# A change to a kernel

A Trainium2 kernel in raw Bass. Each change is traced through the code before it is run; then its result is given, and at the end why.

## The inputs

From the reference program:

~~~python
D_MODEL = 1024
BATCH = 1
SEQ = 256
DEPTH = 1
D_MIX = D_MODEL
GLA_HEADS = 4
GLA_HEAD_V = (D_MIX // 2) // GLA_HEADS
GLA_HEAD_K = GLA_HEAD_V // 2
GLA_GATE_RANK = 16
GLA_GATE_TAU = 16.0
GLA_CHUNK = 64
MOBA_HEADS = 4
MOBA_HEAD_DIM = (D_MIX - GLA_HEADS * GLA_HEAD_V) // MOBA_HEADS
MOBA_BLOCK = 256
MOBA_TOPK = 3
MOBA_QUERY_GROUP = 8
ROPE_THETA = 10000.0
D_FF = -(-8 * D_MODEL // (3 * 256)) * 256
EPS = 1e-6
GLA_QK = GLA_HEADS * GLA_HEAD_K
GLA_V = GLA_HEADS * GLA_HEAD_V
MOBA_W = MOBA_HEADS * MOBA_HEAD_DIM
IN_SIZES = (GLA_QK, GLA_QK, GLA_V, GLA_V, GLA_GATE_RANK, MOBA_W, MOBA_W, MOBA_W)
IN_OFFSETS = tuple(int(o) for o in np.cumsum((0,) + IN_SIZES))
D_IN_PROJ = IN_OFFSETS[-1]
kernel_name = "hymba_gla_moba_hybrid_block"
_drawn_inputs = setup_inputs
def setup_inputs(seed: int = 0) -> dict:
    key = jax.random.key(seed)
    ks = jax.random.split(key, 16)
    f32 = jnp.float32
    nrm = lambda k, shape, fan: jax.random.normal(k, shape, f32) * (fan ** -0.5)
    gain = lambda k, shape: 1.0 + 0.02 * jax.random.normal(k, shape, f32)
    x = jax.random.normal(ks[0], (BATCH, SEQ, D_MODEL), f32)
    offsets = jax.random.randint(ks[1], (BATCH, 1), 0, 1024, dtype=jnp.int32)
    positions = (offsets + jnp.arange(SEQ, dtype=jnp.int32)[None, :]).astype(jnp.int32)
    return {
        "x": x,
        "positions": positions,
        "norm1_gain": gain(ks[2], (DEPTH, D_MODEL)),
        "w_in": nrm(ks[3], (DEPTH, D_MODEL, D_IN_PROJ), D_MODEL),
        "w_gate_up": nrm(ks[4], (DEPTH, GLA_GATE_RANK, GLA_QK), GLA_GATE_RANK),
        "b_gate": 0.1 * jax.random.normal(ks[5], (DEPTH, GLA_QK), f32),
        "gla_out_gain": gain(ks[6], (DEPTH, GLA_HEAD_V)),
        "moba_out_gain": gain(ks[7], (DEPTH, MOBA_HEAD_DIM)),
        "w_out": nrm(ks[8], (DEPTH, D_MIX, D_MODEL), D_MIX),
        "norm2_gain": gain(ks[9], (DEPTH, D_MODEL)),
        "w_ffn_gate": nrm(ks[10], (DEPTH, D_MODEL, D_FF), D_MODEL),
        "w_ffn_up": nrm(ks[11], (DEPTH, D_MODEL, D_FF), D_MODEL),
        "w_ffn_down": nrm(ks[12], (DEPTH, D_FF, D_MODEL), D_FF),
        "final_norm_gain": gain(ks[13], (D_MODEL,)),
    }
def setup_inputs(seed=0):
    import zlib
    import numpy as np
    out = dict(_drawn_inputs(seed))
    spreads = {}
    factors = {'b_gate': 3.565,
     'gla_out_gain': 7.518,
     'moba_out_gain': 4.533,
     'norm2_gain': 4.757,
     'final_norm_gain': 2.75}
    for name, (base, spread) in spreads.items():
        noise = np.random.default_rng([zlib.crc32(name.encode()), seed]).standard_normal(out[name].shape)
        drawn = base * np.exp(spread * noise) if base else spread * noise
        out[name] = __import__('jax').numpy.asarray(drawn.astype(out[name].dtype))
    for name, factor in factors.items():
        out[name] = (out[name] * factor).astype(out[name].dtype)
    return out
~~~

## The kernel

This version passes the check below. Parts that the changes do not touch are left out, as marked.

~~~python
from contextlib import ExitStack
import numpy as np
import concourse.bass as bass
from concourse import mybir
P = 128
SEQ, D = 256, 1024
T = SEQ // P
KC = D // P
HEADS = 4
DV = 128
DK = 64
PAIRS = HEADS // 2
# ... lines 13 to 17 left out
HALF = DV // 2
# ... lines 19 to 25 left out
UNIT = 2048
RAW, RING = 3, 6
# ... lines 28 to 32 left out
LOW_COPIES = [P, KC, P // (2 * RANK), RANK]
# ... lines 34 to 49 left out
NORM1_ROW, NORM2_ROW, GLA_ROW, MOBA_ROW, GAIN_ROWS = 0, KC, 2 * KC, 2 * KC + 1, 2 * KC + 2
# ... lines 51 to 63 left out
def build_block(nc, x, positions, norm1_gain, w_in, w_gate_up, b_gate, gla_out_gain, moba_out_gain,
# ... lines 65 to 69 left out
    with ExitStack() as ctx:
        def sb(name, shape, dt=f32):
            return ctx.enter_context(nc.sbuf_tensor(name, [P, *shape], dt))
        def sem(name):
            return ctx.enter_context(nc.semaphore(name))
        acc = ctx.enter_context(nc.psum_tensor("acc", [P, 4, 512], f32))
        aux = ctx.enter_context(nc.psum_tensor("aux", [P, 4, 512], f32))
        raw = sb("raw", [RAW, UNIT])
        w_hi = sb("w_hi", [RING, UNIT], f32r)
        w_lo = sb("w_lo", [RING, UNIT], f32r)
        x_sb = sb("x_sb", [T, D])
        aT_hi = sb("aT_hi", [KC, SEQ], f32r)
        aT_lo = sb("aT_lo", [KC, SEQ], f32r)
        pT_hi = sb("pT_hi", [2, SEQ], f32r)
        pT_lo = sb("pT_lo", [2, SEQ], f32r)
        ident = sb("ident", [P])
        tri_mid = sb("tri_mid", [P], f32r)
        tri_cum = sb("tri_cum", [P], f32r)
        tri_rest = sb("tri_rest", [P], f32r)
        gla_mask = sb("gla_mask", [P])
        causal = sb("causal", [2 * P])
        half_pi = sb("half_pi", [1])
        one = sb("one", [1])
        minus_half = sb("minus_half", [2 * HEADS])
        gains = sb("gains", [GAIN_ROWS])
        low_raw = sb("low_raw", [KC, RANK])
        w_up = sb("w_up", [QK])
        pos_f = sb("pos_f", [T])
        cos_t = sb("cos_t", [T, HALF])
        sin_t = sb("sin_t", [T, HALF])
        ss = sb("ss", [2, T])
        ss_f = sb("ss_f", [len(X3_PARTS)])
        ms_f = sb("ms_f", [len(X3_PARTS)])
        ms = sb("ms", [3, T])
        rstd = sb("rstd", [3, T])
        ss_h = sb("ss_h", [2, 2 * HEADS])
        ms_h = sb("ms_h", [2, 2 * HEADS])
        l2_h = sb("l2_h", [2 * HEADS])
        rstd_h = sb("rstd_h", [2, 2 * HEADS])
        lowT = sb("lowT", [SEQ])
        glaT = sb("glaT", [GLA_TILES, P])
        state = sb("state", [HEADS, DV])
        row_max = sb("row_max", [2 * HEADS])
        neg_max = sb("neg_max", [2 * HEADS])
        row_sum = sb("row_sum", [2 * HEADS])
        gv = sb("gv", [T, W])
        mv = sb("mv", [T, W])
        reuse_a = sb("reuse_a", [1024])
        reuse_b = sb("reuse_b", [1024])
        reuse_c = sb("reuse_c", [1536])
        reuse_d = sb("reuse_d", [1024])
        reuse_e = sb("reuse_e", [2048])
        reuse_f = sb("reuse_f", [2048])
        gate_bias = mv[:, 0, W - QK:W]
        rot_tmp = mv[:, :, 0:HEADS * HALF].rearrange("p t (h d) -> p t h d", h=HEADS)
        low_w = w_hi[:, RING - 1, 0:KC * P].rearrange("p (k r w n) -> p k r w n", k=KC, w=2, n=RANK)
        turns_hi = w_lo[:, RING - 2, 0:P]
        pos_i = reuse_c[0:T, 0:P].bitcast(i32)
        pos_rows = reuse_c[0:T, P:2 * P]
# ... lines 129 to 135 stand in the diff
        gqk = reuse_a[:, :].rearrange("p (t n) -> p t n", t=T)
        o_gla = reuse_a[:, :].rearrange("p (t h v) -> p t h v", t=T, h=HEADS)
        soft = reuse_b[:, 0:512].rearrange("p (t n) -> p t n", t=T)
        log_a = reuse_b[:, 512:1024].rearrange("p (t n) -> p t n", t=T)
        log_hi = pT_hi[:, :, :].rearrange("p k s -> p (k s)")
        log_lo = pT_lo[:, :, :].rearrange("p k s -> p (k s)")
        a_gla = reuse_b[:, :].rearrange("p (t h s) -> p t h s", t=T, h=HEADS)
        q_mid, k_mid = (reuse_c[:, 512 * i:512 * i + 512].rearrange("p (t n) -> p t n", t=T) for i in range(2))
        q_cum, k_end = (reuse_c[:, 1024 + QK * i:1024 + QK * (i + 1)] for i in range(2))
        gla_rows = reuse_c[:, 0:GLA_TILES * P].rearrange("p (n c i) -> p c n i", c=QUADS, i=SQUARE)
        gla_squares = reuse_f[:, 0:GLA_TILES * P].rearrange("p (c n i) -> p c n i", c=QUADS, i=SQUARE)
        squares = reuse_c[:, 0:1024]
        silu_g = reuse_c[:, 0:512].rearrange("p (t n) -> p t n", t=T)
        hiddenT = reuse_c[:, 1024:1536]
        hidden = reuse_c[:, 512:1024].rearrange("p (t n) -> p t n", t=T)
        out_sb = reuse_e[:, :].rearrange("p (t n) -> p t n", t=T)
        gla_headsT = reuse_b[:, :].rearrange("p (t h s) -> p t h s", t=T, h=HEADS)
        head_squares_sb = reuse_c[:, 0:1024].rearrange("p (t c h i) -> p t c h i", t=T, c=QUADS, i=SQUARE)
        m_raw = reuse_d[:, :].rearrange("p (t h d) -> p t h d", t=T, h=HEADS)
        o_moba = m_raw
        m_flat = reuse_d[:, :].rearrange("p (t n) -> p t n", t=T)
        m_rot = reuse_e[:, :].rearrange("p (w t h d) -> p w t h d", w=2, t=T, h=HEADS)
        s_0 = reuse_e[:, 0:512].rearrange("p (h k) -> p h k", h=HEADS)
        s_1 = reuse_e[:, 512:1536].rearrange("p (h k) -> p h k", h=HEADS)
        m_columns = reuse_a[:, :].rearrange("p (c n i) -> p c n i", c=QUADS, i=SQUARE)
        mT_q = reuse_f[:, 0:1024].rearrange("p (t h s) -> p t h s", t=T, h=HEADS)
        mT_k = reuse_f[:, 1024:2048].rearrange("p (h s) -> p h s", h=HEADS)
        m_rows = reuse_e[:, 0:1024].rearrange("p (n c i) -> p c n i", c=QUADS, i=SQUARE)
        m_squares = reuse_c[:, 0:1024].rearrange("p (c n i) -> p c n i", c=QUADS, i=SQUARE)
        probT = reuse_f[:, 0:1536].rearrange("p (b h q) -> p b h q", b=3, h=HEADS)
        silu_r = reuse_f[:, 0:1024].rearrange("p (t h v) -> p t h v", t=T, h=HEADS)
        x2T_left = reuse_b[:, :].rearrange("p (t k s) -> p t k s", t=T, k=4)
        x2_squares = reuse_d[:, :].rearrange("p (t c k i) -> p t c k i", t=T, c=QUADS, i=SQUARE)
        ang, turns, turns_lo, sin_arg = (reuse_e[:, n * T * HALF:(n + 1) * T * HALF] for n in range(4))
        x_loaded = [sem(f"x_loaded_{t}") for t in range(T)]
        rows_loaded = sem("rows_loaded")
        norm1_loaded = sem("norm1_loaded")
# ... lines 173 to 179 stand in the diff
        pos_loaded = sem("pos_loaded")
        freq_loaded = sem("freq_loaded")
        pos_cast = sem("pos_cast")
        pos_in_psum = sem("pos_in_psum")
        pos_ready = sem("pos_ready")
        freq_in_psum = sem("freq_in_psum")
        freq_ready = sem("freq_ready")
        gain_f_loaded = sem("gain_f_loaded")
        raw_loaded = [sem(f"raw_loaded_{s}") for s in range(RAW)]
        out_stored = sem("out_stored")
        consts_built = sem("consts_built")
        ident_built = sem("ident_built")
        pool_seq = sem("pool_seq")
        act_seq = sem("act_seq")
        dve_seq = sem("dve_seq")
        gains_in_psum = sem("gains_in_psum")
        gains_ready = sem("gains_ready")
        xT_in_psum = sem("xT_in_psum")
        xT_hi_ready = sem("xT_hi_ready")
        xT_lo_ready = sem("xT_lo_ready")
        first_hi_ready = sem("first_hi_ready")
        first_lo_ready = sem("first_lo_ready")
        low_hi_ready = sem("low_hi_ready")
        low_lo_ready = sem("low_lo_ready")
        low_in_psum = sem("low_in_psum")
        hi_ready = sem("hi_ready")
        lo_ready = sem("lo_ready")
        unit_used = sem("unit_used")
        ss_ready = sem("ss_ready")
        rstd_ready = sem("rstd_ready")
        rstd_h_ready = sem("rstd_h_ready")
        ms_h_ready = sem("ms_h_ready")
        angles_ready = sem("angles_ready")
        sin_ready = sem("sin_ready")
        tile0_in_psum = sem("tile0_in_psum")
        block_ready = sem("block_ready")
        rotated = sem("rotated")
        lowT_ready = sem("lowT_ready")
        logits_in_psum = sem("logits_in_psum")
        logits_ready = sem("logits_ready")
        soft_ready = sem("soft_ready")
        log_a_ready = sem("log_a_ready")
        cum_in_psum = sem("cum_in_psum")
        cum_exp_ready = sem("cum_exp_ready")
        gla_ops_ready = sem("gla_ops_ready")
        gla_squares_ready = sem("gla_squares_ready")
        glaT_ready = sem("glaT_ready")
        m_squares_ready = sem("m_squares_ready")
        m_moved_out = sem("m_moved_out")
        m_columns_back = sem("m_columns_back")
        mT_q_ready = sem("mT_q_ready")
        mT_in_psum = sem("mT_in_psum")
        mT_by_act = sem("mT_by_act")
        mT_by_dve = sem("mT_by_dve")
        a_zeroed = sem("a_zeroed")
        a_in_psum = sem("a_in_psum")
        a_ready = sem("a_ready")
        scores_in_psum = sem("scores_in_psum")
        max_ready = sem("max_ready")
# ... lines 239 to 285 left out
        def _(sp):
# ... lines 287 to 291 left out
            for n in range(KC):
# ... lines 293 to 318 left out
            for row, n_rows, src in ((NORM2_ROW, KC, norm2_gain.rearrange("l (k p) -> (l k) p", p=P)),
                                     (GLA_ROW, 1, gla_out_gain), (MOBA_ROW, 1, moba_out_gain)):
                sp.dma_start(other_rows[row - KC:row - KC + n_rows, :], src).then_inc(rows_loaded, 16)
# ... lines 322 to 324 left out
            sp.dma_start(gate_bias, b_gate.to_broadcast([P, QK])).then_inc(bias_loaded, 16)
# ... lines 326 to 355 left out
            sp.dma_start(gain_f, final_norm_gain.unsqueeze(0).to_broadcast([P, D])).then_inc(gain_f_loaded, 16)
# ... lines 357 to 368 left out
        def _(pool):
# ... lines 370 to 374 left out
            then(nc.gpsimd.memset(ident[:, :], 0.0))
            nc.gpsimd.affine_select(out=ident[:, :], in_=ident[:, :], compare_op=ALU.not_equal, fill=1.0, base=0,
# ... lines 377 to 387 left out
            then(nc.gpsimd.memset(minus_half[:, :], -0.5))
            for dst, tri in ((tri_mid[:, :], mid), (tri_cum[:, :], cum), (gla_mask[:, :], gla_mask[:, :])):
                nc.gpsimd.affine_select(out=dst, in_=tri, compare_op=ALU.is_ge, fill=0.0, base=0,
                                        pattern=[[1, P]], channel_multiplier=-1)
            nc.gpsimd.affine_select(out=tri_rest[:, :], in_=rest, compare_op=ALU.is_ge, fill=0.0, base=-1,
                                    pattern=[[-1, P]], channel_multiplier=1)
            diagonal = causal[:, P:2 * P]
            then(nc.gpsimd.affine_select(out=diagonal, in_=diagonal, compare_op=ALU.is_ge, fill=MASKED, base=0,
                                         pattern=[[-1, P]], channel_multiplier=1))
            nc.gpsimd.memset(tri_mid[0:MID, MID:P].bitcast(f32), 0.0)
            before_mid = tri_mid[0:MID, 0:MID].bitcast(f32)
            then(nc.gpsimd.memset(before_mid, -1.0 / TAU))
            nc.gpsimd.affine_select(out=tri_mid[0:MID, 0:MID], in_=before_mid, compare_op=ALU.is_ge, fill=0.0, base=-1,
                                    pattern=[[-1, MID]], channel_multiplier=1).then_inc(consts_built, 1)
            pool.wait_ge(consts_built, 1)
            def wide_rstd(norm, t):
                pool.wait_ge(ss_ready, norm * T + t + 1)
                then(nc.gpsimd.tensor_scalar(ms[:, norm, t:t + 1], ss[:, norm, t:t + 1], 1.0 / D, EPS, ALU.mult, ALU.add))
                nc.gpsimd.tensor_tensor(rstd[:, norm, t:t + 1], ms[:, norm, t:t + 1], minus_half[:, 0:1],
                                        ALU.pow).then_inc(rstd_ready, 1)
            pool.wait_ge(low_hi_ready, 1)
            nc.gpsimd.tensor_tensor(low_w[:, :, :, 1, :], low_raw[:, :, :].unsqueeze(2).to_broadcast(LOW_COPIES),
                                    low_w[:, :, :, 0, :].bitcast(f32), ALU.subtract).then_inc(low_lo_ready, 1)
            for t in range(T):
                wide_rstd(0, t)
            pool.wait_ge(cum_in_psum, 1)
            nc.gpsimd.memset(reuse_b[:, :], 0.0).then_inc(a_zeroed, 1)
            for group in range(2):
                pool.wait_ge(ms_h_ready, group + 1)
                nc.gpsimd.tensor_tensor(rstd_h[:, group, :], ms_h[:, group, :], minus_half[:, :],
                                        ALU.pow).then_inc(rstd_h_ready, 1)
            for t in range(T):
                wide_rstd(1, t)
            for n, (t, lo, hi) in enumerate(X3_PARTS[:3]):
                pool.wait_ge(x3_sums_ready, n + 1)
                last = nc.gpsimd.tensor_scalar(ms_f[:, n:n + 1], ss_f[:, n:n + 1], ms_f[:, n - 1:n] if lo else EPS, None, ALU.add)
                if t == 1:
                    last.then_inc(ms_first_ready, 1)
                else:
                    then(last)
                if hi == D:
                    nc.gpsimd.tensor_tensor(rstd[:, 2, t:t + 1], ms_f[:, n:n + 1], minus_half[:, 0:1],
                                            ALU.pow).then_inc(rstd_ready, 1)
            pool.wait_ge(ms_ready, 1)
            nc.gpsimd.tensor_tensor(rstd[:, 2, 1:2], ms_f[:, 4:5], minus_half[:, 0:1], ALU.pow).then_inc(rstd_ready, 1)
        @block.tensor
        def _(pe):
            def product(dst, k, t, right_hi, right_lo, first, last, left_hi=aT_hi, left_lo=aT_lo):
                tok = slice(t * P, (t + 1) * P)
                nc.tensor.matmul(dst, left_hi[:, k, tok], right_hi, start=first, stop=False)
                nc.tensor.matmul(dst, left_hi[:, k, tok], right_lo, start=False, stop=False)
                return nc.tensor.matmul(dst, left_lo[:, k, tok], right_hi, start=False, stop=last)
            def unit_ready(u):
                pe.wait_ge(hi_ready, u - EARLY + 1)
                pe.wait_ge(lo_ready, u - EARLY + 1)
            def weights(slot, width, k, lo=0, hi=None):
                hi = width if hi is None else hi
                return (w_hi[:, slot, k * width + lo:k * width + hi], w_lo[:, slot, k * width + lo:k * width + hi])
# ... lines 446 to 453 stand in the diff
                    for k in (2 * bank, 2 * bank + 1):
                        last = nc.tensor.transpose(aux[:, bank, (k % 2) * SEQ + t * P:(k % 2) * SEQ + (t + 1) * P],
                                                   x_sb[:, t, k * P:(k + 1) * P], ident[:, :])
                    if t == T - 1:
                        last.then_inc(xT_in_psum, 1)
            pe.wait_ge(x_loaded[0], 16)
            x_transposed(0, range(4))
            pe.wait_ge(norm1_loaded, 16)
            nc.tensor.transpose(acc[:, 3, NORM1_ROW:NORM1_ROW + KC], gain_rows[0:KC, :],
# ... lines 463 to 476 stand in the diff
                pe.wait_ge(xT_hi_ready, k + 1)
                pe.wait_ge(first_hi_ready, k) if k else pe.wait_ge(row0_hi_ready, 1)
                for t in range(T):
                    nc.tensor.matmul(acc[:, t, :], aT_hi[:, k, toks[t]], right_hi, start=k == 0, stop=False)
                pe.wait_ge(first_lo_ready, k + 1)
                for t in range(T):
                    nc.tensor.matmul(acc[:, t, :], aT_hi[:, k, toks[t]], right_lo, start=False, stop=False)
                pe.wait_ge(xT_lo_ready, k + 1)
                for t in range(T):
                    last = nc.tensor.matmul(acc[:, t, :], aT_lo[:, k, toks[t]], right_hi, start=False, stop=k == KC - 1)
                    if k == KC - 1 and t == 0:
                        last.then_inc(tile0_in_psum, 1)
                if k % 4 == 3:
                    last.then_inc(unit_used, 1)
            def other_gains():
                pe.wait_ge(gains_ready, 1)
                pe.wait_ge(rows_loaded, 48)
                nc.tensor.transpose(aux[:, 3, 0:GAIN_ROWS - KC], other_rows[0:GAIN_ROWS - KC, :],
                                    ident[0:GAIN_ROWS - KC, 0:GAIN_ROWS - KC]).then_inc(gains_in_psum, 1)
            def gate_low():
                pe.wait_ge(low_hi_ready, 1)
                pe.wait_ge(low_lo_ready, 1)
                pe.wait_ge(xT_hi_ready, KC)
                pe.wait_ge(xT_lo_ready, KC)
                for k in range(KC):
                    left = w_hi[:, RING - 1, k * P:(k + 1) * P]
                    nc.tensor.matmul(aux[:, 2, 0:SEQ], left, aT_hi[:, k, :], start=k == 0, stop=False)
                    last = nc.tensor.matmul(aux[:, 2, 0:SEQ], left, aT_lo[:, k, :], start=False, stop=k == KC - 1)
                last.then_inc(low_in_psum, 1)
            def in_unit(u, midway=()):
                b, h = u // 2, u % 2
                unit_ready(u)
                if b >= 2 and h == 0:
                    pe.wait_ge(block_ready, 2 * (b - 1))
                for t in range(T):
                    for k in range(4):
                        last = product(acc[:, 2 * (b % 2) + t, :], 4 * h + k, t, *weights(u % RING, 512, k),
                                       h == 0 and k == 0, h == 1 and k == 3)
                    if h == 1 and t == 0:
                        last.then_inc(tile0_in_psum, 1)
                    if t == 0:
                        for step in midway:
                            step()
                last.then_inc(unit_used, 1)
            def transposes(bank, blocks):
                for n, src in enumerate(blocks):
                    last = nc.tensor.transpose(aux[:, bank, n * P:(n + 1) * P], src, ident[:, :])
                return last
            def logits():
                pe.wait_ge(lowT_ready, 1)
                pe.wait_ge(up_loaded, 32)
                for t in range(T):
                    last = nc.tensor.matmul(aux[:, 1, t * QK:(t + 1) * QK], lowT[:, t * P:(t + 1) * P], w_up[:, :], start=True, stop=True)
                last.then_inc(logits_in_psum, 1)
            def cumulate():
                pe.wait_ge(log_a_ready, 1)
                pe.wait_ge(consts_built, 1)
                nc.tensor.matmul(aux[:, 2, :], tri_mid[:, :], log_hi, start=True, stop=False)
# ... lines 535 to 556 left out
            def moba_scores():
# ... lines 558 to 565 left out
                for h in range(HEADS):
                    last = nc.tensor.matmul(aux[:, 2 + h // 2, (h % 2) * SEQ:(h % 2 + 1) * SEQ], mT_q[:, 1, h, :],
# ... lines 568 to 605 left out
                    last.then_inc(gla_in_psum, 1)
            def heads_transposed(group, banks):
                for t, bank in enumerate(banks):
                    n = 2 * group + t
                    pe.wait_ge(heads_ready, n + 1)
                    o = (o_moba, o_gla)[group]
                    transposes(bank, [o[:, t, h, :] for h in range(HEADS)]).then_inc(headsT_in_psum, 1)
            def out_product(t, group, n):
                for k in range(4):
                    u = IN_UNITS + 2 * group + k // 2
                    last = product(acc[:, 2 * t + n, :], group * HEADS + k, t,
                                   *weights(u % RING, D, k % 2, 512 * n, 512 * n + 512),
                                   group == 0 and k == 0, group == 1 and k == 3)
                    if t == 1 and n == 1 and k % 2:
                        last.then_inc(unit_used, 1)
                if group == 1 and not (t == 1 and n == 1):
                    last.then_inc(mixed_in_psum, 1)
            def x2_right_transposed(t):
                pe.wait_ge(x2_ready, 2 * t + 2)
                transposes(X2T_BANKS[t], [x_sb[:, t, k * P:(k + 1) * P] for k in range(4, KC)]).then_inc(x2T_in_psum, 1)
            def gate_up(slot, h, t, parity):
                for k in range(4):
                    last = product(aux[:, GATE_UP_BANKS[parity][t], :], 4 * h + k, t, *weights(slot, 512, k),
                                   h == 0 and k == 0, h == 1 and k == 3)
                if t == 1:
                    last.then_inc(unit_used, 1)
                elif h == 1:
                    last.then_inc(gu_in_psum, 1)
            def last_hidden_transposed():
                pe.wait_ge(hidden_ready, PHASES * 2)
                transposes(1, [hidden[:, t, k * P:(k + 1) * P] for k in range(2)
                               for t in range(T)]).then_inc(hiddenT_in_psum, 1)
            def down_part(slot, t, lo_col, hi_col, first=False, last=False, ks=(0, 1), stop=False):
                left = (aT_hi, aT_lo) if last else (pT_hi, pT_lo)
                n = lo_col // 512
                for k in ks:
                    ins = product(acc[:, 2 * t + n, lo_col - 512 * n:hi_col - 512 * n], k, t,
                                  *weights(slot, D, k, lo_col, hi_col), first and k == 0, (last or stop) and k == 1, *left)
                return ins
            def hiddenT_ready(j):
                pe.wait_ge(hiddenT_hi_ready, j)
                pe.wait_ge(hiddenT_lo_ready, j)
            def down(slot, j, first=False):
                hiddenT_ready(j)
                for t in range(T):
                    for n in range(2):
                        last = down_part(slot, t, 512 * n, 512 * n + 512, first)
                last.then_inc(unit_used, 1)
            def gate_up_phase(u, slot, parity):
                for h in range(2):
                    unit_ready(u + h)
                    for t in range(T):
                        gate_up((slot + h) % RING, h, t, parity)
            def ffn_phase(j, u, slot, parity, first=False):
                gate_up_phase(u, slot, parity)
                unit_ready(u + 2)
                down((slot + 2) % RING, j, first=first)
            midway = {2: [logits], 7: [moba_k_transposed], 8: [moba_scores],
                      9: [probs_transposed], 10: [moba_outputs, gla_updates], 11: [gla_outputs, lambda: heads_transposed(0, (3, 0))]}
# ... lines 665 to 670 stand in the diff
                in_unit(u, midway.get(u, ()))
                for step in after.get(u, ()):
                    step()
            for t in range(T):
                pe.wait_ge(headsT_hi_ready, t + 1)
                pe.wait_ge(headsT_lo_ready, t + 1)
                pe.wait_ge(block_ready, 10) if t == 0 else pe.wait_ge(silu_r_ready, 2)
                for n in range(2):
                    if t == 0 and n == 0:
                        unit_ready(IN_UNITS + 1)
                    out_product(t, 0, n)
            unit_ready(IN_UNITS + 3)
            for t in range(T):
                pe.wait_ge(headsT_hi_ready, 2 + t + 1)
                pe.wait_ge(headsT_lo_ready, 2 + t + 1)
                for n in range(2):
                    out_product(t, 1, n)
                    if t == 1 and n == 0:
                        x2_right_transposed(0)
            for t in range(T):
                for h in range(2):
                    unit_ready(PHASE0 + h)
                    pe.wait_ge(x2T_hi_ready, t * KC + h * 4 + 4)
                    pe.wait_ge(x2T_lo_ready, t * KC + h * 4 + 4)
                    gate_up((PHASE0 + h) % RING, h, t, 0)
                if t == 0:
                    x2_right_transposed(1)
            ffn_phase(1, phase_unit(1), phase_unit(1), 1, first=True)
            with pe.Fori(0, LOOPED) as i:
                for a in range(2):
                    ffn_phase(i * 2 + (2 + a), i * 6 + phase_unit(2 + a), phase_unit(2 + a), a)
            j, u = PHASES - 1, phase_unit(PHASES - 1)
            gate_up_phase(u, u, j % 2)
            before, final = (u + 2) % RING, (UNITS - 1) % RING
            unit_ready(u + 2)
            hiddenT_ready(j)
            down_part(before, 0, 0, 512)
            down_part(before, 0, 512, D, ks=(0,))
            last_hidden_transposed()
            down_part(before, 0, 512, D, ks=(1,))
            down_part(before, 1, 0, 512)
            unit_ready(UNITS - 1)
            hiddenT_ready(PHASES)
            for t, lo, hi in X3_PARTS[:2]:
                down_part(final, t, lo, hi, last=True).then_inc(down_in_psum, 1)
            down_part(before, 1, 512, D, stop=True).then_inc(partial_in_psum, 1)
            down_part(final, *X3_PARTS[2], last=True).then_inc(down_in_psum, 1)
            for bank, (t, lo, hi) in zip(LAST_BANKS, X3_PARTS[3:]):
                for k in range(2):
                    last = product(aux[:, bank, 0:hi - lo], k, t, *weights(final, D, k, lo, hi), k == 0, k == 1, aT_hi, aT_lo)
                last.then_inc(down_in_psum, 1)
        @block.scalar
        def _(act):
            n_seq = [0]
            def then(ins):
                n_seq[0] += 1
                ins.then_inc(act_seq, 1)
                act.wait_ge(act_seq, n_seq[0])
            act.dma_start(gain_rows[0:KC, :], norm1_gain.rearrange("l (k p) -> (l k) p", p=P)).then_inc(norm1_loaded, 16)
            act.dma_start(freq_row, inv_freq).then_inc(freq_loaded, 16)
            act.dma_start(pos_i, positions.rearrange("b (t p) -> (b t) p", p=P)).then_inc(pos_loaded, 16)
            nc.scalar.preload_act_table(ACT.Exp)
            def split_as(slot, fills, used=None):
# ... lines 734 to 736 left out
                nc.scalar.copy(w_hi[:, slot % RING, :], raw[:, slot % RAW, :]).then_inc(hi_ready, 1)
            def split(u):
                split_as(u, fill(u), u - RING + 1 if u >= RING else None)
# ... lines 740 to 742 left out
            def take_block(b, dst):
                for t in range(T):
# ... lines 745 to 749 left out
                    nc.scalar.activation(dst[:, t], acc[:, 2 * (b % 2) + t, :], ACT.Copy,
                                         scale=rstd[:, 0, t:t + 1]).then_inc(block_ready, 1)
            def take_xT(chunks):
                for k in chunks:
                    act.wait_ge(xT_in_psum, k // 2 + 1)
                    nc.scalar.mul(aT_hi[:, k, :], aux[:, k // 2, (k % 2) * SEQ:(k % 2 + 1) * SEQ],
# ... lines 756 to 762 left out
            for n in range(1, KC):
                split_first(n)
                if n % 2:
                    take_xT((n + 1, n + 2) if n < KC - 1 else ())
            act.wait_ge(low_loaded, 16)
            nc.scalar.copy(low_w[:, :, :, 0, :], low_raw[:, :, :].unsqueeze(2).to_broadcast(LOW_COPIES)).then_inc(low_hi_ready, 1)
# ... lines 769 to 845 left out
            def take_r(t):
                nc.scalar.activation(silu_r[:, t, :, :], acc[:, 2 + t, :].rearrange("p (h v) -> p h v", h=HEADS), ACT.Silu,
# ... lines 848 to 882 left out
            def take_x2T_right(t):
                act.wait_ge(x2T_in_psum, t + 1)
                for k in range(4, KC):
# ... lines 886 to 917 left out
            def ffn_phase(j, u, fills, slot, parity, n_units=3):
                act.wait_ge(hiddenT_built, j)
                act.wait_ge(unit_used, u)
                take_hiddenT(pT_hi[:, :, :], hiddenT)
                for n in range(n_units):
                    split_as(slot + 3 + n, fills + (1 if (slot + n) % RAW >= EARLY else 0), u + (n + 4 - RING))
                take_gate(j, u, parity)
            ffn_phase(1, phase_unit(1), fill(phase_unit(2) + 1), phase_unit(1), 1)
            with act.Fori(0, LOOPED) as i:
                for a in range(2):
                    ffn_phase(i * 2 + (2 + a), i * 6 + phase_unit(2 + a), i * 2 + fill(phase_unit(3 + a) + 1),
                              phase_unit(2 + a), a)
            ffn_phase(PHASES - 1, phase_unit(PHASES - 1), fill(phase_unit(PHASES) + 1), phase_unit(PHASES - 1),
                      (PHASES - 1) % 2, n_units=1)
            act.wait_ge(hiddenT_in_psum, 1)
            take_hiddenT(aT_hi[:, 0:2, :], aux[:, 1, :])
            def x3_squares(n):
                t, lo, hi = X3_PARTS[n]
                act.wait_ge(x3_ready, n + 1)
                nc.scalar.activation(reuse_f[:, t * D + lo:t * D + hi], x_sb[:, t, lo:hi], ACT.Square, scale=ROOT_D,
                                     accum_out=ss_f[:, n:n + 1]).then_inc(x3_sums_ready, 1)
            for n in range(2):
                x3_squares(n)
            act.wait_ge(rstd_ready, 2 * T + 1)
            act.wait_ge(gained, 1)
            nc.scalar.mul(out_sb[:, 0, 0:512], out_sb[:, 0, 0:512], rstd[:, 2, 0:1]).then_inc(out0_left_ready, 1)
            for n in range(2, 5):
                x3_squares(n)
            act.wait_ge(rstd_ready, 2 * T + 2)
            act.wait_ge(gained, 5)
            lo, hi = OUT1_ACT
            nc.scalar.mul(out_sb[:, 1, lo:hi], out_sb[:, 1, lo:hi], rstd[:, 2, 1:2]).then_inc(out1_right_ready, 1)
            act.wait_ge(out1_right_ready, 1)
            act.dma_start(out[0, P:SEQ, lo:hi], out_sb[:, 1, lo:hi]).then_inc(out_stored, 16)
        @block.vector
        def _(dve):
            n_seq = [0]
            def then(ins):
                n_seq[0] += 1
                ins.then_inc(dve_seq, 1)
                dve.wait_ge(dve_seq, n_seq[0])
            def split(u, slot=None):
                slot = u if slot is None else slot
                dve.wait_ge(hi_ready, u - EARLY + 1)
                nc.vector.tensor_tensor(w_lo[:, slot % RING, :], raw[:, slot % RAW, :],
                                        w_hi[:, slot % RING, :].bitcast(f32), ALU.subtract).then_inc(lo_ready, 1)
            def lo_of_scaled(out_lo, src, gain, hi):
                return nc.vector.scalar_tensor_tensor(out=out_lo, in0=src, scalar=gain, in1=hi.bitcast(f32),
                                                      op0=ALU.mult, op1=ALU.subtract)
            def take_xT(chunks):
                for k in chunks:
                    dve.wait_ge(xT_hi_ready, k // 2 * 2 + 2)
                    lo_of_scaled(aT_lo[:, k, :], aux[:, k // 2, (k % 2) * SEQ:(k % 2 + 1) * SEQ],
                                 gains[:, NORM1_ROW + k:NORM1_ROW + k + 1], aT_hi[:, k, :]).then_inc(xT_lo_ready, 1)
            def split_first(n):
                slot, cols = n // 4, slice((n % 4) * 512, (n % 4 + 1) * 512)
                if n:
                    dve.wait_ge(first_hi_ready, n)
                else:
                    dve.wait_ge(first_loaded[0], 16)
                    nc.vector.tensor_copy(w_hi[:, 0, cols], raw[:, 0, cols]).then_inc(row0_hi_ready, 1)
# ... lines 979 to 992 stand in the diff
                take_xT((n,))
                split_first(n)
            def nearest_turns():
                then(nc.vector.tensor_scalar(turns, ang, 1.0 / (2.0 * np.pi), MAGIC, ALU.mult, ALU.add))
                then(nc.vector.tensor_scalar(turns, turns, -MAGIC, None, ALU.add))
            def take_off(n, part):
                then(nc.vector.scalar_tensor_tensor(out=ang, in0=n, scalar=-part, in1=ang, op0=ALU.mult, op1=ALU.add))
            dve.wait_ge(pos_in_psum, 1)
            nc.vector.tensor_copy(pos_f[:, :], acc[:, 3, KC:KC + T]).then_inc(pos_ready, 1)
            dve.wait_ge(freq_in_psum, 2)
            dve.wait_ge(pos_ready, 1)
            for t in range(T):
                last = nc.vector.tensor_scalar(ang[:, t * HALF:(t + 1) * HALF], freq[:, :], pos_f[:, t:t + 1], None, ALU.mult)
            then(last)
            nearest_turns()
            then(nc.vector.tensor_copy(turns_hi, turns))
            then(nc.vector.tensor_tensor(turns_lo, turns, turns_hi.bitcast(f32), ALU.subtract))
            split(2)
            for part in two_pi_parts(5)[:2]:
                take_off(turns_hi.bitcast(f32), part)
                take_off(turns_lo, part)
            dve.wait_ge(low_in_psum, 1)
            nc.vector.tensor_copy(lowT[:, :], aux[:, 2, 0:SEQ]).then_inc(lowT_ready, 1)
            dve.wait_ge(gains_in_psum, 2)
            nc.vector.tensor_copy(gains[:, KC:GAIN_ROWS], aux[:, 3, 0:GAIN_ROWS - KC]).then_inc(gains_ready, 1)
            take_off(turns_hi.bitcast(f32), two_pi_parts(5)[2])
            take_off(turns_lo, two_pi_parts(5)[2])
            split(3)
            dve.wait_ge(logits_in_psum, 1)
            dve.wait_ge(rstd_ready, T)
            dve.wait_ge(bias_loaded, 16)
            for t in range(T):
                last = nc.vector.scalar_tensor_tensor(out=log_a[:, t, :], in0=aux[:, 1, t * QK:(t + 1) * QK],
                                                      scalar=rstd[:, 0, t:t + 1], in1=gate_bias, op0=ALU.mult, op1=ALU.add)
            last.then_inc(logits_ready, 1)
            for part in two_pi_parts(5)[3:]:
                take_off(turns_hi.bitcast(f32), part)
                take_off(turns_lo, part)
            split(4)
            dve.wait_ge(soft_ready, 1)
            then(nc.vector.scalar_tensor_tensor(out=log_a, in0=log_a, scalar=0.0, in1=soft, op0=ALU.min, op1=ALU.subtract))
            then(nc.vector.tensor_copy(log_hi, reuse_b[:, 512:1024]))
            nc.vector.tensor_tensor(log_lo, reuse_b[:, 512:1024], log_hi.bitcast(f32), ALU.subtract).then_inc(log_a_ready, 1)
            split(5)
            nearest_turns()
            for part in two_pi_parts(3):
                take_off(turns, part)
            then(nc.vector.tensor_scalar(ang, ang, PI_BELOW, -PI_BELOW, ALU.min, ALU.max))
            nc.vector.scalar_tensor_tensor(out=sin_arg, in0=ang, scalar=-1.0, in1=ang, op0=ALU.mult, op1=ALU.max).then_inc(angles_ready, 1)
            def rotate(which):
                dve.wait_ge(block_ready, 4 + 2 * which)
                dve.wait_ge(sin_ready, 1)
                cos, sin = (v[:, :, :].unsqueeze(2).to_broadcast([P, T, HEADS, HALF]) for v in (cos_t, sin_t))
                a, b = m_raw[:, :, :, 0:HALF], m_raw[:, :, :, HALF:DV]
                out_a, out_b = m_rot[:, which, :, :, 0:HALF], m_rot[:, which, :, :, HALF:DV]
                nc.vector.tensor_tensor(out_a, a, cos, ALU.mult)
                nc.vector.tensor_tensor(out_b, b, cos, ALU.mult)
                then(nc.vector.tensor_tensor(rot_tmp, b, sin, ALU.mult))
                then(nc.vector.tensor_tensor(out_a, out_a, rot_tmp, ALU.subtract))
                then(nc.vector.tensor_tensor(rot_tmp, a, sin, ALU.mult))
                nc.vector.tensor_tensor(out_b, out_b, rot_tmp, ALU.add).then_inc(rotated, 1)
            dve.wait_ge(cum_exp_ready, 1)
            dve.wait_ge(block_ready, 2)
            nc.vector.scalar_tensor_tensor(out=q_mid, in0=gqk[:, :, 0:QK], scalar=float(DK) ** -0.5, in1=q_mid,
                                           op0=ALU.mult, op1=ALU.mult).then_inc(gla_ops_ready, 1)
            nc.vector.tensor_tensor(k_mid, gqk[:, :, QK:2 * QK], k_mid, ALU.mult).then_inc(gla_ops_ready, 1)
            nc.vector.scalar_tensor_tensor(out=q_cum, in0=gqk[:, 1, 0:QK], scalar=float(DK) ** -0.5, in1=q_cum,
                                           op0=ALU.mult, op1=ALU.mult).then_inc(gla_ops_ready, 1)
            nc.vector.tensor_tensor(k_end, gqk[:, 0, QK:2 * QK], k_end, ALU.mult).then_inc(gla_ops_ready, 1)
            dve.wait_ge(gla_ops_ready, 3)
            nc.vector.transpose(gla_squares, gla_rows).then_inc(gla_squares_ready, 1)
# ... lines 1064 to 1075 left out
            mask = gla_mask[:, :].bitcast(i32).unsqueeze(1).to_broadcast([P, PAIRS, P])
# ... lines 1077 to 1084 left out
            then(nc.vector.tensor_tensor(s_0, aux[:, 1, :].rearrange("p (h k) -> p h k", h=HEADS),
                                         causal[:, P:2 * P].unsqueeze(1).to_broadcast([P, HEADS, P]), ALU.add))
            then(nc.vector.reduce_max(row_max[:, 0:HEADS], s_0, AX.X))
            nc.vector.tensor_scalar(neg_max[:, 0:HEADS], row_max[:, 0:HEADS], -SCALE, None, ALU.mult).then_inc(max_ready, 1)
            for n in range(2):
                dve.wait_ge(scores_in_psum, n + 2)
                last = nc.vector.tensor_tensor(s_1[:, 2 * n:2 * n + 2, :], aux[:, 2 + n, :].rearrange("p (h k) -> p h k", h=2),
                                               causal[:, :].unsqueeze(1).to_broadcast([P, 2, 2 * P]), ALU.add)
# ... lines 1093 to 1106 left out
            def normed(group, t, bank, dst):
                factor = rstd_h[:, group, t * HEADS:(t + 1) * HEADS].unsqueeze(2).to_broadcast([P, HEADS, DV])
# ... lines 1109 to 1160 left out
            def residual(t, n, ready):
                cols = slice(512 * n, 512 * n + 512)
                nc.vector.tensor_tensor(x_sb[:, t, cols], acc[:, 2 * t + n, :], x_sb[:, t, cols], ALU.add).then_inc(ready, 1)
# ... lines 1164 to 1167 left out
            def take_x2T_left(t):
                for k in range(4):
                    dve.wait_ge(x2T_hi_ready, t * KC + k + 1)
                    take_x2T(t, k, x2T_left[:, t, k, :])
            def take_x2T_right(t):
                dve.wait_ge(x2T_hi_ready, (t + 1) * KC)
                for k in range(4, KC):
# ... lines 1175 to 1277 left out
def kernel(**inputs):
# ... lines 1279 to 1284 left out
    arrays["inv_freq"] = _np.power(_np.float32(ROPE_THETA), -_np.arange(HALF, dtype=_np.float32) / HALF)[None].astype(_np.float32)
    args = [nc.dram_tensor(f"in_{name}", a.shape, _mybir.dt.from_np(a.dtype), kind="ExternalInput").ap()
            for name, a in arrays.items()]
    out = nc.dram_tensor("out", (1, SEQ, D), _mybir.dt.float32, kind="ExternalOutput").ap()
# ... lines 1289 to 1291 left out
~~~

## The check

Each version is built for the chip and then run in the instruction-level simulator with its race detector on. The run must end, and the outputs must be finite and agree with the reference within bounds. A version can fail by a data race, a semaphore race, a deadlock, NaN or inf, wrong values, a read of memory that it has not written, or a refusal by the build. The simulator fills memory that was never written with NaN and refuses most reads of bytes that still belong to an earlier tile. The race detector takes semaphore waits and drains, with what follows from them, as order. Queue order serves between TensorE's matmuls and transposes, except in the row-tile case below; on another engine it does not order a compute instruction's write after an earlier compute instruction's read, whatever the distance. It also counts as data races, when nothing orders them, two engines on one PSUM bank and 32-partition quadrant, reads included; two matmuls from different row tiles of one tiling mode into one bank and quadrant; and two Pool instructions in which different Q7 cores both read or both write the same 16 partitions, the cores being counted from each operand's start partition. A wait on an engine's compute instruction covers its earlier compute instructions. Most reads of SBUF or PSUM bytes last written under another tensor's name are refused, padding included.

## Change 1, to the kernel above

~~~diff
--- before.py
+++ after.py
@@ -129,7 +129,7 @@
         freq_row = reuse_c[0:1, 2 * P:2 * P + HALF]
         freq_col = reuse_c[0:HALF, 3 * P:3 * P + 1]
         freq = acc[:, 3, P:P + HALF]
-        warm = w_lo[:, RING - 1, 0:SEQ]
+        warm = nc.const_aps.tensor(1.0, (P, SEQ), mybir.dt.bfloat16)
         gain_rows = reuse_d[:, 0:P]
         other_rows = reuse_d[:, P:2 * P]
         gain_f = reuse_a[:, :]
@@ -173,7 +173,6 @@
         low_loaded = sem("low_loaded")
         bias_loaded = sem("bias_loaded")
         first_loaded = [sem(f"first_loaded_{n}") for n in range(4 * EARLY)]
-        warm_built = sem("warm_built")
         row0_hi_ready = sem("row0_hi_ready")
         up_zeroed = sem("up_zeroed")
         up_loaded = sem("up_loaded")
@@ -446,8 +445,7 @@
             def warm_up(n):
                 for _ in range(n):
                     nc.tensor.matmul(acc[:, 2, 0:SEQ], warm[:, 0:P], warm, start=True, stop=True)
-            pe.wait_ge(warm_built, 1)
-            warm_up(14)
+            warm_up(16)
             pe.wait_ge(ident_built, 1)
             def x_transposed(t, banks):
                 for bank in banks:
@@ -463,14 +461,14 @@
                                 ident[0:KC, 0:KC]).then_inc(gains_in_psum, 1)
             pe.wait_ge(freq_loaded, 16)
             nc.tensor.transpose(acc[0:HALF, 0, 0:1], freq_row, ident[0:1, 0:1]).then_inc(freq_in_psum, 1)
-            warm_up(2)
             pe.wait_ge(x_loaded[1], 16)
             x_transposed(1, range(4))
+            def angle_inputs():
+                pe.wait_ge(pos_cast, 1)
+                nc.tensor.transpose(acc[:, 3, KC:KC + T], pos_rows, ident[0:T, 0:T]).then_inc(pos_in_psum, 1)
+                nc.tensor.transpose(freq, freq_col.to_broadcast([HALF, P]), ident[0:HALF, 0:HALF]).then_inc(freq_in_psum, 1)
             pe.wait_ge(gains_ready, 1)
             pe.wait_ge(freq_ready, 1)
-            nc.tensor.transpose(freq, freq_col.to_broadcast([HALF, P]), ident[0:HALF, 0:HALF]).then_inc(freq_in_psum, 1)
-            pe.wait_ge(pos_cast, 1)
-            nc.tensor.transpose(acc[:, 3, KC:KC + T], pos_rows, ident[0:T, 0:T]).then_inc(pos_in_psum, 1)
             def first_row(k):
                 right_hi, right_lo = weights(k // 4, 512, k % 4)
                 toks = [slice(t * P, (t + 1) * P) for t in range(T)]
@@ -665,6 +663,8 @@
             after = {3: [cumulate], 7: [gla_scores]}
             for k in range(KC):
                 first_row(k)
+                if k == 0:
+                    angle_inputs()
             gate_low()
             other_gains()
             for u in range(EARLY, IN_UNITS):
@@ -979,14 +979,13 @@
                     dve.wait_ge(row0_hi_ready, 1)
                 nc.vector.tensor_tensor(w_lo[:, slot, cols], raw[:, slot, cols], w_hi[:, slot, cols].bitcast(f32),
                                         ALU.subtract).then_inc(first_lo_ready, 1)
-            nc.vector.memset(warm.bitcast(f32), 0.0).then_inc(warm_built, 1)
+            dve.wait_ge(pos_loaded, 16)
+            nc.vector.tensor_copy(pos_rows, pos_i).then_inc(pos_cast, 1)
             dve.wait_ge(gains_in_psum, 1)
             nc.vector.tensor_copy(gains[:, 0:KC], acc[:, 3, 0:KC]).then_inc(gains_ready, 1)
             dve.wait_ge(gains_ready, 1)
             dve.wait_ge(freq_in_psum, 1)
             nc.vector.tensor_copy(freq_col, acc[0:HALF, 0, 0:1]).then_inc(freq_ready, 1)
-            dve.wait_ge(pos_loaded, 16)
-            nc.vector.tensor_copy(pos_rows, pos_i).then_inc(pos_cast, 1)
             split_first(0)
             take_xT((0,))
             for n in range(1, KC):
~~~

### Trace

1. Hunks in order.
 - `warm` changes from a float32r view of `w_lo[:, RING - 1, 0:SEQ]` to a bf16 constant operand of 1.0, shape (128, 256).
 - Semaphore `warm_built` is removed.
 - PE: the wait on `warm_built` goes, and `warm_up(14)` becomes `warm_up(16)` into acc bank 2.
 - PE: `warm_up(2)` after the `freq_row` transpose goes. The pos and freq transposes into acc bank 3 move into `angle_inputs`, with pos now first and freq second.
 - PE: `angle_inputs()` is called after `first_row(0)`.
 - DVE: the `warm` memset goes, and the wait on `pos_loaded` with the `pos_rows` copy moves to the front of the queue.

2. The warm operand. `nc.tensor.matmul(acc[:, 2, 0:SEQ], warm[:, 0:P], warm, start=True, stop=True)` uses one dtype on both sides: 128 stationary columns, 256 moving columns, 256 fp32 = 1024 bytes of output, inside one 2 KiB bank. TensorE may read SBUF bf16, and the result is fp32 in PSUM. Who writes the constant before the first matmul? The printed lines do not show the builder's constant setup, so that point is not decided here; the Trainium skill does not say. Nothing reads the values: every warm matmul has `start=True`, and the first later use of acc bank 2 is `in_unit(2)` (b = 1, bank 2·1 + 0), whose first product has `start=True` too. Finite constants of 1.0 leave nothing behind.

3. The removed memset. Did any other line depend on zeros in `w_lo[:, RING - 1, ...]`? Slot 5 of w_lo is written whole by DVE `split(5)` (`w_lo[:, slot % RING, :]`), and `in_unit(5)` waits on `lo_ready` through `unit_ready`. `turns_hi` is slot 4, and `low_w` lies in w_hi. The only printed waiter on `warm_built` was the PE wait, and it goes with the increment. This closes.

4. The moved DVE copy. `dve.wait_ge(pos_loaded, 16)` is met by the ACT DMA into `pos_i`, which ACT issues third with no wait in front. `pos_rows` is columns 128 to 255 of reuse_c, rows 0 to 1; `pos_i` is columns 0 to 127; `freq_row` is 256 to 319; `freq_col` is column 384. They are disjoint, so the early copy overwrites nothing. Does moving it create a cycle? DVE then waits for `gains_in_psum` 1, which PE gives after `x_loaded[0]`, `ident_built` and `norm1_loaded`, none of which needs DVE in the printed lines. No cycle.

5. PE before the first row. PE waits `gains_ready` 1 and `freq_ready` 1; DVE gives both after reading acc bank 3 (gains) and acc bank 0 (the freq column). `first_row(0)` then starts groups in banks 0 and 1 with `start=k == 0`. The bank 0 read is complete by `freq_ready`, so no reader meets that write. The bank 3 gains read is complete by `gains_ready`.

 Inside `first_row(0)` PE waits `row0_hi_ready`, `first_lo_ready` 1 and `xT_lo_ready` 1. DVE gives all three through `split_first(0)` and `take_xT((0,))`, before its first wait for pos in PSUM. No deadlock: `angle_inputs` needs only `pos_cast` 1, given at the head of the DVE queue.

6. Does a transpose amid the open groups disturb them? By the Trainium skill's page on PSUM, a flag-clearing write clears bits only in the bank it targets, across the quadrants written. Both transposes write bank 3 (columns 8 to 9 and 128 to 191); the open groups lie in banks 0 and 1. Pos and freq have disjoint columns, and neither accumulates, so the bit clearing by the second does not harm the data of the first. The left operands start at partition 0 in both. Values are safe.

7. The consumer of the pair. DVE runs, after the `split_first` loop:
 `dve.wait_ge(pos_in_psum, 1)`
 `nc.vector.tensor_copy(pos_f[:, :], acc[:, 3, KC:KC + T])`
 and only then `dve.wait_ge(freq_in_psum, 2)`.
 PE now runs `... pos_rows ...then_inc(pos_in_psum, 1)` and after it `nc.tensor.transpose(freq, ...).then_inc(freq_in_psum, 1)`, with `freq = acc[:, 3, P:P + HALF]`.

 In the old order freq came first and pos second, so a wait on `pos_in_psum` covered both PE writes to bank 3. Now it covers only the pos transpose. The freq transpose comes later on the queue and is announced by `freq_in_psum` reaching 2, which DVE awaits after its copy. Is the copy ordered against the freq write some other way?

8. Other edges from PE's freq write to DVE's copy. Before the copy DVE waits on `pos_loaded`, `gains_in_psum` 1, `gains_ready`, `freq_in_psum` 1 (the earlier `freq_row` transpose into bank 0), `first_loaded[0]`, `row0_hi_ready`, `first_hi_ready` up to 7 and `xT_hi_ready` up to 8.
 The last two come from ACT. The printed ACT `take_xT` waits `xT_in_psum`, whose increments all come from `x_transposed(1, ...)`, ahead of `first_row(0)` on PE. Lines 756 to 762, where ACT's `split_first` stands, are left out; the printed names it feeds concern raw weights, and no printed wait there refers to the freq transpose. The increments PE makes after `angle_inputs` are `unit_used`, `tile0_in_psum` and later ones, and no printed DVE wait before the copy uses them.

9. Edges the other way: must the copy finish before the freq transpose? The copy increments `pos_ready`, awaited by DVE itself. PE goes from the pos transpose to the freq transpose with no wait between. So nothing orders the two either way.

10. Same bank and quadrant? The freq transpose writes all 128 partitions of acc bank 3 (the `to_broadcast([HALF, P])` input gives 128 output rows). The copy reads all 128 partitions of acc bank 3, columns 8 and 9. The columns are disjoint, but the Trainium skill's PSUM page says a TensorE write and a VectorE read on one bank and quadrant collide even at disjoint columns, and the check counts that as a data race. The actual schedule may put the copy long after, since DVE first does eight splits, but distance in time is not order.

11. Remaining places. `ang` reads `freq` after `freq_in_psum` 2, so it sees the data. `in_unit(2)` writes acc bank 3 with t = 1 after `unit_ready(2)` (`lo_ready` 1), which DVE's `split(2)` gives after `then(last)` has awaited the `ang` reads. `warm_up(16)` in bank 2 meets no printed reader before block 1. These close.

12. Weighing. The constant operand and the moved cast close as far as printed lines reach. The swapped order of the pos and freq transposes leaves DVE's `pos_f` read of acc bank 3 unordered with PE's freq write to that bank on every schedule. The forecast is a data race by PSUM bank conflict, with the values themselves likely right.

Verdict before the run: it fails with a data race (chance of passing: 7 in 100).

### Result

The version failed with a data race.

~~~text
PsumBankConflict: PSUM bank conflict (core 0): DVE READ(acc) and the earlier PE WRITE(acc) both use PSUM bank 3, partitions 0-31, and nothing orders them: the earlier instruction is PE instruction #42 and engine DVE is only synchronized with PE instructions through #41.
Prior Instruction I-362 :  PE Matmult out=[dt.float32@acc_set+1664:[[2048, 128], [1, 64]]] in=[dt.float32@ident_set:[[128, 64], [1, 64]], dt.float32@reuse_c_set+384:[[1536, 64], [0, 128]]] start_tensor_calc=True stop_tensor_calc=True is_transpose=True tile_size=(64, 128) tile_position=(0, 0)  update:S[freq_in_psum]++1
Current Instruction I-1835 : DVE TensorCopy wait:S[pos_in_psum]>=1 out=[dt.float32@pos_f_set:[[2, 128], [1, 2]]] in=[dt.float32@acc_set+1544:[[2048, 128], [1, 2]]]  update:S[pos_ready]++1
Prior Instruction Traceback:
  File
~~~

## Trying a fix

Step 7 found it: PE #42 is the `freq` transpose into acc bank 3, while DVE's `pos_in_psum` wait reaches only #41, the pos transpose. The repair can make that wait cover both; issuing freq first does this and keeps `angle_inputs` and the early cast.

~~~diff
--- before.py
+++ after.py
@@ -465,7 +465,7 @@
             x_transposed(1, range(4))
             def angle_inputs():
+                nc.tensor.transpose(freq, freq_col.to_broadcast([HALF, P]), ident[0:HALF, 0:HALF]).then_inc(freq_in_psum, 1)
                 pe.wait_ge(pos_cast, 1)
                 nc.tensor.transpose(acc[:, 3, KC:KC + T], pos_rows, ident[0:T, 0:T]).then_inc(pos_in_psum, 1)
-                nc.tensor.transpose(freq, freq_col.to_broadcast([HALF, P]), ident[0:HALF, 0:HALF]).then_inc(freq_in_psum, 1)
             pe.wait_ge(gains_ready, 1)
             pe.wait_ge(freq_ready, 1)
~~~

The increment of `pos_in_psum` now follows both bank 3 writes on PE, so the wait before the `pos_f` copy orders both. The gains read of bank 3 is closed by `gains_ready`, and `pos_cast` comes at the head of DVE's queue, so no cycle arises. No count changes, and the two outputs stay in disjoint columns. What remains is a second fault behind this one, perhaps at a left-out line; the printed lines show none. Chance of passing: 92 in 100.

The patched version passed the check.

The run confirms that the patched version passes; it was not run on a chip. The patch cures the fault: `pos_in_psum` is once more raised after both bank 3 writes of `angle_inputs`. It gives up only the pos-first order of the change and keeps the call after `first_row(0)`. DVE would be the other place to mend, by waiting for `freq_in_psum` to reach 2 ahead of the `pos_f` copy.

## Why change 1 failed

Deciding rule: a TensorE write and a VectorE read on one PSUM bank and quadrant need an order between them, even at disjoint columns. It is part of the check, and step 10 applied it.

In the kernel before the change, freq came first and pos second, so the wait on `pos_in_psum` covered both writes.

An overlap on a chip would raise `PSUM_COLLISION` and could corrupt the read. Whether these two would overlap depends on timing: DVE does eight `split_first` steps before the copy, so it likely runs much later. Not run on a chip.

The trace in hindsight. The cause was reached before the run. Steps 7 to 10 decided it and hold: step 7 found the wait covering only pos, step 8 found no other edge to the copy, step 9 found none the other way, and step 10 applied the bank and quadrant rule. Step 2 left the constant's setup open and step 8 rested on left-out ACT lines. The message confirms that no edge reached the freq transpose. The patched version keeps the bf16 constant and the moved cast and passes, which settles the constant's setup for the simulator only.

To carry over. When two TensorE writes into one PSUM bank are reordered, check that each reader on another engine that shares a quadrant with the write that is now last is ordered either after that write or before it, even if the reader touches only the other write's columns.
